# A change to a kernel

A Trainium2 kernel in Tile for eight cores. Each change is traced through the code before it is run; then its result is given, and at the end why.

## The inputs

From the reference program:

~~~python
D_MODEL = 1024
BATCH = 1
SEQ = 512
DEPTH = 2
MIX_WIDTH = D_MODEL
CONV_WIDTH = MIX_WIDTH // 2
ATT_WIDTH = MIX_WIDTH - CONV_WIDTH
HEAD_DIM = 64
N_ATT_HEADS = ATT_WIDTH // HEAD_DIM
N_CONV_GROUPS = CONV_WIDTH // HEAD_DIM
CONV_K = 3
N_MEM = 256
N_XHEADS = 4
XHEAD_DIM = D_MODEL // N_XHEADS
D_FF = 2816
Q_BLOCK = 128
EPS = 1e-6
IN_COLS = 3 * CONV_WIDTH + 3 * ATT_WIDTH + N_ATT_HEADS
SPLITS = [CONV_WIDTH, 2 * CONV_WIDTH, 3 * CONV_WIDTH,
          3 * CONV_WIDTH + ATT_WIDTH, 3 * CONV_WIDTH + 2 * ATT_WIDTH,
          3 * CONV_WIDTH + 3 * ATT_WIDTH]
N_A_LAYERS = DEPTH // 2
N_B_LAYERS = DEPTH - N_A_LAYERS
QB = 128
DA_HEAD_DIM = 64
DA_HEADS = D_MODEL // (2 * DA_HEAD_DIM)
DA_QK = DA_HEADS * 2 * DA_HEAD_DIM
DA_V = DA_HEADS * 2 * DA_HEAD_DIM
DA_IN = 2 * DA_QK + DA_V + DA_V
LAMBDA_INIT = tuple(0.8 - 0.6 * math.exp(-0.3 * l) for l in range(N_A_LAYERS))
SB_HEAD_DIM = 64
SB_HEADS = D_MODEL // SB_HEAD_DIM
SB_W = SB_HEADS * SB_HEAD_DIM
def setup_float32(seed=0):
    out = dict(first_inputs(seed))
    for name, value in second_inputs(seed + 1).items():
        if name != "x":
            out[name + "_2"] = value
    return out
def setup_float32(seed=0):
    import zlib
    import numpy as np
    out = dict(_drawn_inputs(seed))
    spreads = {}
    factors = {'g_xattn': 4.27,
     'a_norm_2': 3.448,
     'a_q_norm_2': 8.0,
     'a_k_norm_2': 6.895,
     'a_lq1_2': 3.239,
     'a_subln_2': 5.957,
     'kv_norm_2': 7.131,
     'b_norm_2': 7.203}
    for name, (base, spread) in spreads.items():
        noise = np.random.default_rng([zlib.crc32(name.encode()), seed]).standard_normal(out[name].shape)
        drawn = base * np.exp(spread * noise) if base else spread * noise
        out[name] = __import__('jax').numpy.asarray(drawn.astype(out[name].dtype))
    for name, factor in factors.items():
        out[name] = (out[name] * factor).astype(out[name].dtype)
    return out
def setup_inputs():
    return {k: jnp.asarray(v).astype(jnp.bfloat16) for k, v in setup_float32(0).items()}
~~~

## The kernel

This version passes the check below. Parts that the changes do not touch are left out, as marked.

~~~python
import heapq
import math
import numpy as np
import concourse.bass as bass
import concourse.tile as tile
from concourse import mybir
F32 = mybir.dt.float32
BF = mybir.dt.bfloat16
HF = mybir.dt.float16
ACT = mybir.ActivationFunctionType
ALU = mybir.AluOpType
AX = mybir.AxisListType
GROUPS = [list(range(8))]
ALLAX = ("core_a", "core_b", "hbm")
RB = 256
NB = 2
EPS = 1e-6
# ... lines 18 to 23 stand in the diff
    c3 = (None, None, ALLAX)
    return {
        "x": c3,
        "g_ffn1": v2, "g_mix": v2, "g_xattn": v2, "g_ffn2": v2,
# ... lines 28 to 31 left out
        "w_xq": (None, None, ("core_a", "core_b")),
    }
def _aliases():
    A = {"dgm0": ("y0", 1)}
    for b in "01":
        A.update({k + b: (t + b, n) for k, t, n in (
            ("dg0", "dg", 1), ("dg1", "mqT", 1), ("rby0", "rb", 1), ("rby1", "bs", 1), ("tmp", "cs", 1), ("xqT", "y", 1),
            ("sqb", "cs", 1), ("f", "sq", 1), ("fa", "th", 2), ("fin", "miney", 1))})
        A.update({"dsq%s0" % b: ("bs" + b, 1), "dsq%s1" % b: ("mqT" + b, 1)})
        A["rbo" + b] = ("dga%s1" % b, 1)
    return A
ALIASES = _aliases()
class Event:
    def __init__(self, n=1):
        self.n, self.t, self.waiters = n, 0, []
# ... lines 47 to 52 stand in the diff
        self.prev = eng
        self.clk[eng] = start + dur
        self.t = start + dur + hop
    def push(self, t, gen, parent, prio):
        heapq.heappush(self.heap, (t, prio, self.seq, gen, parent))
        self.seq += 1
    def set(self, ev):
        ev.n -= 1
        ev.t = max(ev.t, self.t)
        if ev.n == 0:
            for one in ev.waiters:
                self.push(ev.t, *one)
            ev.waiters = []
    def run(self):
        while self.heap:
# ... lines 68 to 71 left out
            except StopIteration:
                if parent is not None:
                    parent[1] = max(parent[1], self.t)
                    parent[2] -= 1
                    if parent[2] == 0:
                        self.push(parent[1], parent[0], parent[3], prio)
                continue
            t = self.t
            if isinstance(r, Event):
                if r.n <= 0:
                    self.push(max(t, r.t), gen, parent, prio)
                else:
                    r.waiters.append((gen, parent, prio))
            elif isinstance(r, list):
                p = [gen, t, len(r), parent]
                for g in r:
# ... lines 88 to 102 stand in the diff
    for v in ap.shape[1:]:
        n *= v
    return n
class Timed:
    def __init__(self, eng, name, d):
        self.eng, self.name, self.d = eng, name, d
    def __getattr__(self, attr):
# ... lines 110 to 112 left out
        def call(*a, **k):
            aps = [v for v in list(a) + list(k.values()) if hasattr(v, "shape")]
# ... lines 115 to 129 left out
        self.ready = Event()
class K:
    def __init__(self, tc, ins, outs):
        self.d = Driver()
        self.tc, self.nc, self.ins, self.outs = tc, TimedNC(tc.nc, self.d), ins, outs
# ... lines 135 to 137 left out
        self.ev = {}
        self.last_pe = None
        self.wt = {}
        self.pr = [0, 1]
        self.xkv = {}
    def event(self, *key, n=1):
        if key not in self.ev:
            self.ev[key] = Event(n)
        return self.ev[key]
    def set(self, *key, n=1):
        self.d.set(self.event(*key, n=n))
# ... lines 149 to 154 stand in the diff
    def pools(self, es):
        tc = self.tc
        self.c = es.enter_context(tc.sbuf_pool(name="const", bufs=1))
        self.w = es.enter_context(tc.sbuf_pool(name="wts", bufs=1))
# ... lines 159 to 168 stand in the diff
    def scr(self, b, i, off, n, dt=F32):
        size = 2 if dt != F32 else 4
        v = self.te[b][1 + i][:].rearrange("p r f -> p (r f)")
        return v[:, off // 4:(off + n * size + 3) // 4].bitcast(dt)[:, 0:n]
    def consts(self):
        nc, c, ins = self.nc, self.c, self.ins
        self.xr = c.tile([128, 4, 128], BF, name="xr")
        nc.sync.dma_start(out=self.xr[:], in_=ins["x"][0].rearrange("(t p) f -> p t f", p=128))
        eye = np.eye(128, dtype=np.float32)
        tri = np.tril(np.ones((128, 128), np.float32))
        stri = np.tril(np.ones((128, 128), np.float32), -1)
        half = 8
        inv = np.power(np.float32(500000.0), -np.arange(half, dtype=np.float32) / np.float32(half)).astype(np.float32)
        ang = (np.arange(512, dtype=np.float32)[:, None] * inv[None, :]).astype(np.float32)
        cs = np.stack([np.cos(ang), np.sin(ang)], 1).astype(np.float32)
        cs = cs.reshape(4, 128, 2, 8).transpose(1, 0, 2, 3).reshape(128, 64)
        self.tab_d = nc.inline_tensor(np.ascontiguousarray(np.concatenate([(1 - tri) * NEG, (1 - stri) * NEG, cs], 1).astype(np.float32)), name="ctab")
        eye_d = nc.inline_tensor(eye, name="eyetab")
        self.id32 = c.tile([128, 128], F32, name="id32")
        nc.scalar.dma_start(out=self.id32[:], in_=eye_d[:])
        g1 = c.tile([128, 2], BF, name="g1")
        nc.scalar.dma_start(out=g1[:], in_=ins["g_ffn1"][:, :].rearrange("l p -> p l"))
        self.idb = c.tile([128, 128], BF, name="idb")
        self.idh = c.tile([128, 128], HF, name="idh")
# ... lines 193 to 203 left out
        self.svr = c.tile([128, 4, 128], HF, name="svr")
# ... lines 205 to 227 left out
    def gains(self):
        nc, c, ins = self.nc, self.c, self.ins
# ... lines 230 to 239 left out
        for n in ["a_norm_2", "b_norm_2"]:
            nc.sync.dma_start(out=gb[:, col:col + 1], in_=ins[n][:, :].rearrange("l p -> p l"))
            self.gi[n] = col
            col += 1
        nc.sync.dma_start(out=gb[0:64, col:col + 2], in_=ins["g_att_out"][:, :].rearrange("l p -> p l"))
        nc.sync.dma_start(out=gb[64:128, col:col + 2], in_=ins["g_conv_out"][:, :].rearrange("l p -> p l"))
        self.gi["g_y"] = col
        self.ncol = col + 2
        self.cwb = c.tile([128, 2, 3], BF, name="cwb")
        nc.sync.dma_start(out=self.cwb[64:128], in_=ins["w_conv"][:, :, :].rearrange("l k p -> p l k"))
        self.bfb = c.tile([1, 2], BF, name="bfb")
        nc.sync.dma_start(out=self.bfb[:], in_=ins["b_f"][:, :].rearrange("l o -> o l"))
        self.gmb = c.tile([128, 2, 8], BF, name="gmb")
        for l in range(2):
            nc.sync.dma_start(out=self.gmb[:, l, :], in_=ins["g_mem"][l, :].rearrange("(k p) -> p k", p=128))
        self.drow = c.tile([1, 512], BF, name="drow")
        for i, n in enumerate(["a_q_norm_2", "a_k_norm_2", "a_lq1_2", "a_lk1_2", "a_lq2_2", "a_lk2_2"]):
            nc.sync.dma_start(out=self.drow[:, i * 64:(i + 1) * 64], in_=ins[n][:, :])
        nc.sync.dma_start(out=self.drow[:, 384:512], in_=ins["a_subln_2"][:, :])
    def gains_cast(self):
        nc, c = self.nc, self.c
        nc.vector.tensor_copy(self.gv[:, 2:self.ncol], self.gb[:, 2:self.ncol])
        self.gfa = c.tile([128, 1], F32, name="gfa")
# ... lines 263 to 269 left out
        nc.vector.tensor_copy(self.idh[:], self.id32[:])
        nc.vector.tensor_copy(self.mb[:], self.tab[:, 0:128])
        nc.vector.tensor_copy(self.mbs[:], self.tab[:, 128:256])
    def da_consts(self):
        nc, c = self.nc, self.c
        r = self.kT[0:1, :]
        row = self.ub[0:1, 0:400]
        nc.vector.tensor_copy(r, self.drow[:])
        nc.vector.memset(row, 0.0)
        nc.vector.tensor_scalar_mul(row[:, 0:64], r[:, 0:64], 0.125)
        nc.vector.tensor_scalar_mul(row[:, 64:128], r[:, 0:64], 0.125)
        nc.vector.tensor_copy(row[:, 128:192], r[:, 64:128])
        nc.vector.tensor_copy(row[:, 192:256], r[:, 64:128])
        nc.vector.tensor_scalar_mul(row[:, 256:384], r[:, 384:512], 0.5 * (1.0 - LI))
        nc.vector.tensor_mul(r[:, 0:64], r[:, 128:192], r[:, 192:256])
        nc.vector.tensor_mul(r[:, 64:128], r[:, 256:320], r[:, 320:384])
        sm = c.tile([1, 2], F32, name="lsm")
        nc.vector.tensor_reduce(sm[:], r[:, 0:128].rearrange("p (a b) -> p a b", a=2), axis=AX.X, op=ALU.add)
        nc.scalar.activation(sm[:], sm[:], ACT.Exp)
        nc.vector.scalar_tensor_tensor(row[:, 384:385], sm[:, 0:1], LI, sm[:, 1:2], op0=ALU.add, op1=ALU.subtract)
        yield PE
        ps = self.ps([128, 400])
        self.mm(ps[:], self.ones[0:1, :], row, True, True)
        self.dac = c.tile([128, 400], F32, name="dac")
        nc.vector.tensor_copy(self.dac[:], ps[:])
# ... lines 295 to 297 left out
    def buffers(self):
        g = self.g
        self.eh = [g.tile([128, 8, RB // 2], F32, name="eh%d" % b) for b in range(NB)]
        self.el = [g.tile([128, 8, RB // 2 + 4], F32, name="el%d" % b) for b in range(NB)]
        self.te = [[g.tile([128, 8, RB + 4], F32, name="te%d%d" % (b, k)) for k in range(3)] for b in range(NB)]
        self.tm = [[g.tile([128, RB], F32, name="tm%d%d" % (b, k)) for k in range(3)] for b in range(NB)]
        self.kT = g.tile([128, 512], F32, name="kT")
        self.vr = g.tile([128, 4, 64], F32, name="vr")
        self.ub = g.tile([128, 2 + 512], F32, name="ub")
        self.negc = g.tile([1, 512], F32, name="negc")
        self.nsem = 0
    def all_buffers(self):
        return [t[:] for t in self.eh + self.el + [t for ts in self.te for t in ts]]
    def allgather(self, out_ap, in_ap, pattern="R p f -> S p R f"):
        cc = self.cc
        r = cc.sems[self.nsem]
        self.nsem += 1
        inc = cc.remote_dma_broadcast_einops(out_ap, in_ap, remote_sem=r, repeat=pattern)
        cc.wait_inc(r, inc, acquire=[out_ap])
        d = self.d
        size = _free(in_ap) * (4 if in_ap.dtype == F32 else 2) * 1024
        d.clk["pool"] = max(d.t, d.clk["pool"]) + 50
        d.clk["dma"] = max(d.clk["pool"] + 260, d.clk["dma"]) + size * 2.9 / 1048.576
        return (d.clk["dma"] + 400,)
    def square(self, src, tag, scale=1.0):
        sq = self.st([128, RB], F32, tag)
        self.nc.scalar.activation(sq[:], src, ACT.Square, scale=scale)
        return sq
    def rstd(self, ms, k, tag, eps=False):
        rs = self.st([128, k], F32, "rs" + tag, 2)
# ... lines 328 to 331 left out
    def send_norm(self, b, gs, mode, final=False):
        print("EST", b, round(self.d.t), flush=True)
        return (yield from self.send_norm2(b, gs, mode, final))
    def send_norm2(self, b, gs, mode, final=False):
# ... lines 336 to 339 left out
        halves, arr = [], []
# ... lines 341 to 359 left out
        for i, sq in enumerate(sqs):
# ... lines 361 to 387 left out
    def bcast(self, dg, b, tag="rb"):
        ps = self.ps([128, RB], tag="sm", bufs=2)
        self.mm(ps[:], self.ones[:], dg[:].rearrange("p a b -> p (a b)"), True, True)
        rb = self.st([128, RB], F32, tag + str(b), 1)
# ... lines 392 to 399 left out
    def gate(self, dma):
        if self.last_pe is not None and self.d.t > 5000:
            self.tc.add_manual_dep(dma.ins, self.last_pe.ins.name, mybir.DependencyInfo(mybir.DependencyClass.Sync, mybir.DependencyReason.DATA), reason="weight pacing")
# ... lines 403 to 409 left out
        for i, (key, t0, fn) in enumerate(items):
# ... lines 411 to 440 left out
    def ld_wi(self, key):
        wi = self.w.tile([128, 8, 4, 128], BF, tag="gu", name="wi", bufs=2)
# ... lines 443 to 470 left out
        for dst, off in ((0, 1536), (64, 512), (128, 2048), (192, 1024), (320, 0), (384, 2560)):
# ... lines 472 to 489 left out
    def load_x(self):
        nc, ins = self.nc, self.ins
        for b in range(NB):
            xt = self.xT[b]
            ps = self.ps([128, RB], BF)
            for t in range(2):
                self.tr(ps[:, t * 128:(t + 1) * 128], self.xr[:, 2 * b + t, :], self.idb[:])
            nc.vector.tensor_copy(xt[:], ps[:])
    def ffn(self, n, l, two, b):
        nc = self.nc
        kts = [(128, lambda k, u: gu[:, k, u, 0:256:2]), (128, lambda k, u: gu[:, k, u, 1:256:2]), (96, lambda k, u: gu[:, k, u, 256:352])]
        ph = 2 if two else 1
        dt = BF if two else HF
        ev, arr, nm = yield from self.send_norm(b, [self.G("g_" + n, l)], "hl" if two else "h")
        yield arr[0]
# ... lines 505 to 526 stand in the diff
            nc.vector.scalar_tensor_tensor(th[0:m], th[0:m], 1.0, gs[0:m, 0, :], op0=ALU.add, op1=ALU.mult)
            if two:
                nc.vector.scalar_tensor_tensor(th[0:m], th[0:m], 0.5, gs[0:m, 1, :], op0=ALU.mult, op1=ALU.mult)
                yield 0
                nc.scalar.copy(tm[0:m, 0, :], th[0:m])
                yield 0
                nc.vector.tensor_sub(tm[0:m, 1, :], th[0:m], tm[0:m, 0, :])
# ... lines 534 to 545 stand in the diff
            yield ta[kt]
            yield PE
            for h in range(ph):
# ... lines 549 to 560 stand in the diff
    def recip(self, den, tag):
        rd = self.st([128, 1], F32, "rd" + tag, 2)
        self.nc.vector.reciprocal(rd[:], den[:])
        return rd
    def mix_att(self, l, b, t, qT, y):
        nc = self.nc
        q = 2 * b + t
        nk = (q + 1) * 128
        u = "%d%d" % (b, t)
        P = self.scr(b, 0, 2048 * t, nk)
        PT = self.scr(b, 0, 4096 + 2048 * t, nk)
        yield PE
# ... lines 573 to 579 stand in the diff
        nc.vector.tensor_scalar_mul(dg[:], self.id32[:], rd[:])
        yield PE
        pt = self.psS()
        for kb in range(q + 1):
            self.mm(pt[:, kb * 128:(kb + 1) * 128], P[:, kb * 128:(kb + 1) * 128], dg[:], True, True)
        nc.scalar.copy(PT, pt[:, 0:nk])
        yield PE
        o = self.ps([64, 128], tag="sm", bufs=2)
        for kb in range(q + 1):
            self.mm(o[:], self.vr[:, kb, :], PT[:, kb * 128:(kb + 1) * 128], kb == 0, kb == q)
        nc.vector.tensor_copy(y[0:64, t * 128:(t + 1) * 128], o[:])
        yield 0
    def mix(self, l, b):
        nc = self.nc
        ev, arr, nm = yield from self.send_norm(b, [self.G("g_mix", l)], "hl")
# ... lines 595 to 597 left out
        kT, ub, negc, cw = self.kT, self.ub, self.negc, self.cw
        c0 = b * RB
        qT = self.mq[b]
        cs = self.st([128, RB], F32, "cs%d" % b)
        bs = self.st([128, RB], F32, "bs%d" % b)
# ... lines 603 to 605 left out
        def forget():
            nc.vector.tensor_scalar(f[:], f[:], self.bf[:, l:l + 1], None, op0=ALU.add)
            a = self.st([1, RB], F32, "fa%d" % b)
            yield 0
            if b == 0:
                nc.scalar.preload_act_table_set("natural_log_exp_and_others")
            nc.scalar.activation(a[:], f[:], ACT.Abs)
            nc.scalar.activation(a[:], a[:], ACT.Exp, scale=-1.0)
            nc.scalar.activation(a[:], a[:], ACT.Ln, bias=1.0)
            yield 0
            nc.vector.scalar_tensor_tensor(f[:], f[:], 0.0, a[:], op0=ALU.min, op1=ALU.subtract)
            if b:
                yield self.event("mixk", l)
            nc.vector.tensor_tensor_scan(negc[:, c0:c0 + RB], self.ones[0:1, 0:1].to_broadcast([1, RB]), f[:],
# ... lines 620 to 626 stand in the diff
                for k in range(8):
                    self.mm(ps[:], wm[:, k, t * 128:(t + 1) * 128], ev[h][:, k, :], k == 0 and h == 0, k == 7 and h == 1)
# ... lines 629 to 653 stand in the diff
        if b == 0:
            self.set("mixk", l)
        self.set("done", ("wm", l), n=2)
        yield 0
        def conv():
            nc.vector.tensor_scalar_mul(y[64:128], ub[64:128, c0:c0 + RB], cw[64:128, l, 0:1])
            nc.vector.scalar_tensor_tensor(y[64:128], ub[64:128, c0 + 1:c0 + 1 + RB], cw[64:128, l, 1:2], y[64:128], op0=ALU.mult, op1=ALU.add)
            nc.vector.scalar_tensor_tensor(y[64:128], ub[64:128, c0 + 2:c0 + 2 + RB], cw[64:128, l, 2:3], y[64:128], op0=ALU.mult, op1=ALU.add)
            nc.vector.tensor_mul(y[64:128], y[64:128], bs[64:128])
            yield 0
        def wrap(t):
            yield from self.mix_att(l, b, t, qT, y)
# ... lines 666 to 669 left out
        sq = self.square(y[:], "sq%d" % b)
# ... lines 671 to 677 left out
        te = self.te[b][0][:]
        arr = self.allgather(te, m[:])
# ... lines 680 to 685 left out
        rs = self.rstd(ss[:], 4, "y%d" % b)
# ... lines 687 to 696 left out
        for gi in range(2):
            rb = self.bcast(dgs[gi], b, "rby%d" % gi)
# ... lines 699 to 701 left out
    def mem(self):
# ... lines 703 to 708 left out
        scr = self.st([128, 1024], F32, "own0")
# ... lines 710 to 725 left out
    def mem_kv(self, l):
# ... lines 727 to 734 left out
        kT = self.st([128, 2, 256], F32, "xkT%d" % l)
# ... lines 736 to 744 left out
        for m in range(2):
            yield PE
            ps = self.ps([128, 256])
            for k in range(8):
                for h in range(2):
                    self.mm(ps[:], mg[h][:, k, m * 128:(m + 1) * 128], wk[:, k, 1, :], k == 0 and h == 0, k == 7 and h == 1)
            nc.vector.tensor_scalar_mul(v[:, m, :], ps[:], self.rsm[:, m:m + 1])
            yield 0
        self.xkv[l] = (kT, v)
        self.set("done", ("wkv", l))
        self.set("xkv", l)
    def xattn(self, l, b):
        nc = self.nc
        u = "x%d" % b
        ev, arr, nm = yield from self.send_norm(b, [self.G("g_xattn", l)], "hl")
        yield arr[0]
        yield self.event("w", ("wq", l))
        yield self.event("xkv", l)
# ... lines 763 to 768 stand in the diff
            for h in range(2):
                for k in range(8):
                    self.mm(ps[:, m, :], wq[:, k, m * 128:(m + 1) * 128], ev[h][:, k, bass.ds(par, 128)], k == 0 and h == 0, k == 7 and h == 1)
                if m == 0 and h == 0:
                    yield arr[1]
                    yield PE
        yield nm.ready
        rbo = self.st([128, 128], F32, "rbo%d" % b)
        nc.vector.tensor_copy(rbo[:], nm.rb[:, bass.ds((self.vpid % 2) * 128, 128)])
# ... lines 778 to 790 stand in the diff
        nc.vector.tensor_scalar_mul(dga[:], self.id32[:], rd[:])
        yield PE
        pt = self.psS()
        for kb in range(2):
            self.mm(pt[:, kb * 128:(kb + 1) * 128], P[:, kb * 128:(kb + 1) * 128], dga[:], True, True)
# ... lines 796 to 798 left out
        for m in range(2):
            for kb in range(2):
                self.mm(o[:, m, :], v[:, kb, m * 128:(m + 1) * 128], PT[:, kb * 128:(kb + 1) * 128], kb == 0, kb == 1)
        m32 = self.st([128, RB + 4], F32, "miney%d" % b)
        mine = m32[:, 0:RB].bitcast(BF).rearrange("p (h m f) -> p h m f", h=2, m=2)
# ... lines 804 to 806 left out
        arr = self.allgather(oe, m32[:, 0:RB])
# ... lines 808 to 810 left out
        oev = oe.bitcast(BF)
        yield PE
        ps = self.ps([128, RB])
        for hd in range(4):
            for m in range(2):
                for h in range(2):
                    self.mm(ps[:].rearrange("p (a f) -> p a f", a=2), wo[:, hd * 2 + m, :], oev[:, 2 * hd:2 * hd + 2, (h * 2 + m) * 128:(h * 2 + m + 1) * 128], hd == 0 and m == 0 and h == 0, hd == 3 and m == 1 and h == 1)
        nc.vector.tensor_add(self.x(b), self.x(b), ps[:])
        self.set("done", ("wo", "xo", l), n=2)
    def diff_att(self, b, t, z, mine):
        nc = self.nc
        q = 2 * b + t
        nk = (q + 1) * 128
        u = "%d%d" % (b, t)
        kT = self.kT
        def gate():
            th = self.st([128, 128], F32, "dth" + u)
            nc.scalar.activation(th[:], z[:, 384:512], ACT.Tanh, scale=0.5)
            yield 0
            nc.vector.scalar_tensor_tensor(th[:], th[:], 1.0, z[:, 384:512], op0=ALU.add, op1=ALU.mult)
            nc.vector.tensor_mul(th[:], th[:], self.dac[:, 256:384])
            nonlocal gth
            gth = th
        gth = None
        vr = self.vr[:].rearrange("p a c -> p (a c)").bitcast(HF).rearrange("p (a c) -> p a c", a=4)
        yield 0
        sq = self.st([128, 256], F32, "dsq" + u)
        nc.scalar.activation(sq[:], z[:, 0:256], ACT.Square, scale=0.125)
# ... lines 839 to 841 left out
        nc.vector.tensor_reduce(ss[:], sq[:].rearrange("p (a d) -> p a d", a=4), axis=AX.X, op=ALU.add)
        rs = self.rstd(ss[:], 4, "d" + u, True)
        yield 0
        nc.vector.tensor_mul(z4, z4, rs[:].unsqueeze(2).to_broadcast([128, 4, 64]))
        nc.vector.tensor_mul(z[:, 0:256], z[:, 0:256], self.dac[:, 0:256])
        t1, t2 = z4[:, :, 0:8], z4[:, :, 8:16]
        cos = self.rope[:, q, 0:1, :].to_broadcast([128, 4, 8])
        sin = self.rope[:, q, 1:2, :].to_broadcast([128, 4, 8])
        ra = self.st([128, 4, 4, 8], F32, "ra%d" % b)
        nc.vector.tensor_mul(ra[:, 0], t1, cos)
        nc.vector.tensor_mul(ra[:, 1], t2, sin)
        nc.vector.tensor_mul(ra[:, 2], t1, sin)
        nc.vector.tensor_mul(ra[:, 3], t2, cos)
        nc.vector.tensor_sub(t1, ra[:, 0], ra[:, 1])
        nc.vector.tensor_add(t2, ra[:, 2], ra[:, 3])
        nc.scalar.copy(vr[:, q, :], z[:, 256:384])
        yield PE
        tp = self.ps([128, 2, 128])
        for j in range(2):
            self.tr(tp[:, j, :], z[:, j * 128:(j + 1) * 128], self.id32[:])
        qT = self.st([128, 128], F32, "dga" + u)
        nc.scalar.copy(qT[:], tp[:, 0, :])
        nc.vector.tensor_copy(kT[:, q * 128:(q + 1) * 128], tp[:, 1, :])
        yield 0
        self.set("dk", q)
        self.d.push(self.d.t + 1000, gate(), None, self.pr[b])
        if q:
            yield self.event("dk", q - 1)
        Ps, dens = [], []
        for c in range(2):
            yield PE
            S = self.psS()
            self.mm(S[:, 0:nk], qT[c * 64:c * 64 + 64, :], kT[c * 64:c * 64 + 64, 0:nk], True, False)
# ... lines 875 to 881 stand in the diff
        nc.scalar.activation(Ps[1], Ps[1], ACT.Copy, scale=r1[:])
        yield 0
        A = self.scr(b, t, 4096, nk, HF)
        nc.vector.scalar_tensor_tensor(A, Ps[0], r0[:], Ps[1], op0=ALU.mult, op1=ALU.subtract)
        yield PE
        at = self.psS(HF)
        for kb in range(q + 1):
            self.tr(at[:, kb * 128:(kb + 1) * 128], A[:, kb * 128:(kb + 1) * 128], self.idh[:])
        AT = self.scr(b, t, 5120, nk, HF)
        nc.scalar.copy(AT, at[:, 0:nk])
        yield PE
        o = self.ps([128, 128], tag="sm", bufs=2)
        for kb in range(q + 1):
            self.mm(o[:], AT[:, kb * 128:(kb + 1) * 128], vr[:, kb, :], kb == 0, kb == q)
        oq = self.st([128, 128], F32, "oq" + u)
        os_ = self.st([128, 1], F32, "os" + u)
        nc.scalar.activation(oq[:], o[:], ACT.Square, accum_out=os_[:], scale=128.0 ** -0.5)
        nc.vector.tensor_mul(oq[:], o[:], gth[:])
        ro = self.rstd(os_[:], 1, "o" + u, True)
        yield 0
        nc.vector.tensor_scalar_mul(oq[:], oq[:], ro[:])
        yield PE
        ot = self.ps([128, 128], tag="sm", bufs=2)
        self.tr(ot[:], oq[:], self.id32[:])
        nc.vector.tensor_copy(mine[:, t * 128:(t + 1) * 128], ot[:])
        yield 0
    def diff(self, b):
        nc = self.nc
        ev, arr, nm = yield from self.send_norm(b, [self.gfa[:]], "hl", final=True)
        m32 = self.st([128, RB + 4], F32, "miney%d" % b)
        mine = m32[:, 0:RB // 2].bitcast(HF)
        r12 = self.st([128, 2], F32, "r12%d" % b)
        scaled, kids = Event(), Event(2)
        def scales():
            yield nm.ready
            r1, ss = nm.rs, nm.ss
# ... lines 918 to 920 left out
            r2 = self.rstd(s2[:], 2, "b%d" % b, True)
            yield 0
            nc.vector.tensor_mul(r12[:], r1[:], r2[:])
# ... lines 924 to 936 stand in the diff
                for k in range(8):
                    self.mm(ps[:], ev[h][:, k, t * 128:(t + 1) * 128], wi[:, k].rearrange("p u c -> p (u c)"), k == 0 and h == 0, k == 7 and h == 1)
# ... lines 939 to 948 stand in the diff
        arr = self.allgather(oe, m32[:, 0:RB // 2])
        oev = oe.bitcast(HF)
        yield arr
        yield self.event("w", ("wo", "diff", 0))
        wo = self.wt["wo", "diff", 0]
        yield PE
        ps = self.ps([128, RB])
        for k in range(8):
            self.mm(ps[:], wo[:, k, :], oev[:, k, :], k == 0, k == 7)
        nc.vector.tensor_add(self.x(b), self.x(b), ps[:])
        self.set("done", ("wo", "diff", 0), n=2)
    def sb_att(self, b, t, hd, qT, th, mine):
        nc = self.nc
        q = 2 * b + t
        nk = (q + 1) * 128
        lo, hi = hd * 64, hd * 64 + 64
        skT, svr = self.skT, self.svr
        i = 4 * hd + 2 * b + t
        off = (0, 1600, 4800, 0, 0, 1600, 4800, 0)[i]
        buf, which = ((0, 0), (0, 0), (0, 0), (0, 1), (1, 0), (1, 0), (1, 0), (1, 1))[i]
        nb = self.scr(buf, which, off, nk + 1)
        A = self.scr(buf, which, off + 4 * nk + 4, nk, HF)
        AT = self.scr(buf, which, off + 6 * nk + 4, nk, HF)
        yield PE
        S = self.psS()
        self.mm(S[:, 0:nk], qT[lo:hi, t * 128:(t + 1) * 128], skT[lo:hi, 0:nk], True, False)
        self.mm(S[:, nk - 128:nk], self.idb[:], self.mbs[:], False, True)
        nc.scalar.activation(nb[:, 0:nk], S[:, 0:nk], ACT.Sigmoid, scale=-1.0)
        yield 0
        nc.vector.memset(nb[:, nk:nk + 1], 1.0)
        nc.vector.tensor_tensor_scan(nb[:, 0:nk][:, ::-1], nb[:, 0:nk][:, ::-1], self.zero[:, 0:1].to_broadcast([128, nk]), 1.0, op0=ALU.mult, op1=ALU.add)
        nc.vector.tensor_sub(A, nb[:, 1:nk + 1], nb[:, 0:nk])
        yield PE
        at = self.psS(HF)
        for kb in range(q + 1):
            self.tr(at[:, kb * 128:(kb + 1) * 128], A[:, kb * 128:(kb + 1) * 128], self.idh[:])
        nc.scalar.copy(AT, at[:, 0:nk])
        yield PE
        o = self.ps([128, 128], tag="sm", bufs=2)
        for kb in range(q + 1):
            self.mm(o[lo:hi, :], svr[:, kb, lo:hi], AT[:, kb * 128:(kb + 1) * 128], kb == 0, kb == q)
        nc.vector.scalar_tensor_tensor(mine[lo:hi, t * 128:(t + 1) * 128], o[lo:hi, :], 0.5, th[lo:hi, t * 128:(t + 1) * 128], op0=ALU.mult, op1=ALU.mult)
        yield 0
    def sb(self, b):
        nc = self.nc
        ev, arr, nm = yield from self.send_norm(b, [self.G("kv_norm_2"), self.G("b_norm_2")], "hh")
        yield arr[0]
        yield self.event("w", ("gu", "sb", 0))
        wi = self.wt["gu", "sb", 0]
# ... lines 998 to 1023 stand in the diff
        yield 0
        if b == 0:
            self.set("sbk")
        else:
            yield self.event("sbk")
        self.set("done", ("gu", "sb", 0), n=2)
        m32 = self.st([128, RB + 4], F32, "miney%d" % b)
        mine = m32[:, 0:RB // 2].bitcast(HF)
        yield [self.sb_att(b, t, hd, qT, th, mine) for t in range(2) for hd in range(2)]
        oe = self.te[b][0][:, :, 0:RB // 2]
        arr = self.allgather(oe, m32[:, 0:RB // 2])
        oev = oe.bitcast(HF)
        yield arr
        yield self.event("w", ("wo", "sb", 0))
        wo = self.wt["wo", "sb", 0]
        fin = self.st([128, 2, 128], BF, "fin%d" % b)
# ... lines 1040 to 1064 left out
        self.pr[b] = PRIO[b]
# ... lines 1066 to 1068 left out
    def build(self):
        d = self.d
        G = [("gu", "ffn1", 0), ("gu", "ffn2", 0), ("gu", "ffn1", 1), ("gu", "ffn2", 1), ("gu", "diff", 0), ("gu", "sb", 0)]
# ... lines 1072 to 1096 left out
~~~

## The check

Each version is built for the chip and then run in the instruction-level simulator with its race detector on. The run must end, and the outputs must be finite and agree with the reference within bounds. A version can fail by a data race, a semaphore race, a deadlock, NaN or inf, wrong values, a read of memory that it has not written, or a refusal by the build. The simulator fills memory that was never written with NaN and refuses most reads of bytes that still belong to an earlier tile. Tile gives a tile its slot at its first write; tiles of one tag take their slots in the order in which the code first writes them, while other ready work may be reordered; a deadlock over slots is found when the kernel is built.

## Change 1, to the kernel above

~~~diff
--- before.py
+++ after.py
@@ -18,6 +18,7 @@
 LI = 0.8 - 0.6 * math.exp(0.0)
 NEG = -30000.0
 PE = "pe"
+BANK = "bank"
 PRIO = (1, 1)
 def input_shard_spec():
     v2 = (None, ALLAX)
@@ -47,6 +48,7 @@
 class Driver:
     def __init__(self):
         self.heap, self.seq, self.t, self.prev = [], 0, 0, None
+        self.banks, self.bank_waiters = 4, []
         self.clk = {"pe": 0, "dve": 0, "act": 0, "pool": 0, "dma": 0}
     def op(self, eng, dur, hop=180):
         start = max(self.t - (120 if eng == self.prev else 0), self.clk[eng])
@@ -88,15 +90,27 @@
                     self.push(t, g, p, prio)
             elif isinstance(r, tuple):
                 self.push(max(t, r[0]), gen, parent, prio)
+            elif r is BANK:
+                if self.banks:
+                    self.banks -= 1
+                    self.push(t, gen, parent, prio)
+                else:
+                    self.bank_waiters.append((gen, parent, prio))
             elif isinstance(r, str) and r != PE:
                 self.push(t, gen, parent, int(r))
             elif r is PE:
                 self.push(t, self.at_pe(gen), parent, prio)
             else:
                 self.push(t + r, gen, parent, prio)
+    def release(self):
+        if self.bank_waiters:
+            self.bank_waiters.sort(key=lambda w: w[2])
+            self.push(self.t, *self.bank_waiters.pop(0))
+        else:
+            self.banks += 1
     def at_pe(self, gen):
         while self.clk["pe"] > self.t + 50:
-            yield (self.clk["pe"] - 40,)
+            yield (self.clk["pe"] + 5,)
         yield from gen
 def _free(ap):
     n = 1
@@ -149,6 +163,9 @@
     def mm(self, out, lhsT, rhs, start, stop):
         self.d.op("pe", max(_free(rhs) * 0.52 * (2 if rhs.dtype == F32 else 1), 35), 0 if not stop else 250)
         self.last_pe = self.nc.tensor.matmul(out, lhsT, rhs, start=start, stop=stop)
+    def spawn(self, gen, b):
+        self.d.push(self.d.t, gen, None, self.pr[b])
+        self.d.t = self.d.clk["pe"]
     def tr(self, out, in_, ident):
         self.d.op("pe", 70)
         self.last_pe = self.nc.tensor.transpose(out, in_, ident)
@@ -159,10 +176,10 @@
         self.s = es.enter_context(tc.sbuf_pool(name="work", bufs=1))
         self.g = es.enter_context(tc.sbuf_pool(name="gath", bufs=1))
         self.p = es.enter_context(tc.psum_pool(name="ps", bufs=1))
-    def ps(self, shape, dt=F32, tag="mm", bufs=3):
+    def ps(self, shape, dt=F32, tag="mm", bufs=6):
         return self.p.tile(shape, dt, tag=tag, name=tag, bufs=bufs)
     def psS(self, dt=F32):
-        return self.p.tile([128, 512], dt, tag="S", name="S", bufs=3)
+        return self.p.tile([128, 512], dt, tag="mm", name="mm", bufs=6)
     def st(self, shape, dt, tag, bufs=1):
         tag, bufs = ALIASES.get(tag, (tag, bufs))
         return self.s.tile(shape, dt, tag=tag, name=tag, bufs=bufs)
@@ -505,22 +522,12 @@
         yield self.event("w", ("gu", n, l))
         gu = self.wt["gu", n, l]
         tv, ta = [], []
-        for kt, (m, wf) in enumerate(kts):
-            tm32 = self.tm[b][kt][:, 0:ph * RB // 2]
-            tm = tm32.bitcast(dt).rearrange("p (h f) -> p h f", h=ph)
-            yield PE
-            ps = self.ps([128, 2, RB])
-            for u in range(2):
-                for h in range(ph):
-                    for k in range(8):
-                        self.mm(ps[0:m, u, :], wf(k, u), ev[h][:, k, :], k == 0 and h == 0, k == 7 and h == ph - 1)
-                    if two and not (u and h):
-                        yield arr[h if kt == 0 else 0]
-                        yield PE
+        def evac(kt, m, ps, tm32, tm):
             yield nm.ready
             rb = nm.rb
             gs = self.st([128, 2, RB], F32, "gs%d" % b, 2)
             nc.vector.tensor_mul(gs[0:m], ps[0:m], rb[0:m].unsqueeze(1).to_broadcast([m, 2, RB]))
+            self.d.release()
             th = self.st([128, RB], F32, "th%d" % b, 2)
             nc.scalar.activation(th[0:m], gs[0:m, 0, :], ACT.Tanh, scale=0.5)
             yield 0
@@ -534,12 +541,31 @@
             else:
                 nc.vector.scalar_tensor_tensor(tm[0:m, 0, :], th[0:m], 0.5, gs[0:m, 1, :], op0=ALU.mult, op1=ALU.mult)
             te = self.te[b][kt][:, :, 0:ph * RB // 2]
-            ta.append(self.allgather(te, tm32))
-            tv.append(te.bitcast(dt))
+            arrival = self.allgather(te, tm32)
+            tv[kt] = te.bitcast(dt)
+            yield arrival
+            self.d.set(ta[kt])
+        for kt, (m, wf) in enumerate(kts):
+            tm32 = self.tm[b][kt][:, 0:ph * RB // 2]
+            tm = tm32.bitcast(dt).rearrange("p (h f) -> p h f", h=ph)
+            yield BANK
+            yield PE
+            ps = self.ps([128, 2, RB])
+            for u in range(2):
+                for h in range(ph):
+                    for k in range(8):
+                        self.mm(ps[0:m, u, :], wf(k, u), ev[h][:, k, :], k == 0 and h == 0, k == 7 and h == ph - 1)
+                    if two and not (u and h):
+                        yield arr[h if kt == 0 else 0]
+                        yield PE
+            ta.append(Event())
+            tv.append(None)
+            self.spawn(evac(kt, m, ps, tm32, tm), b)
         self.set("done", ("gu", n, l), n=2)
         yield ta[0]
         yield self.event("w", ("dn", n, l))
         dn = self.wt["dn", n, l]
+        yield BANK
         ps = self.ps([128, RB])
         for kt in range(3):
             m = kts[kt][0]
@@ -549,12 +575,12 @@
                 for r in range(8):
                     self.mm(ps[:], dn[0:m, r, kt, :], tv[kt][0:m, r, h * RB:(h + 1) * RB], r == 0 and kt == 0 and h == 0, r == 7 and kt == 2 and h == ph - 1)
         nc.vector.scalar_tensor_tensor(self.x(b), ps[:], 0.5, self.x(b), op0=ALU.mult, op1=ALU.add)
+        self.d.release()
         self.set("done", ("dn", n, l), n=2)
     def softmax(self, S, nk, tag, P):
         nc = self.nc
         nm = self.st([128, 1], F32, "nm" + tag, 2)
         nc.vector.tensor_reduce(nm[:], S, axis=AX.X, op=ALU.max, negate=True)
-        yield 0
         den = self.st([128, 1], F32, "den" + tag, 2)
         nc.scalar.activation(P, S, ACT.Exp, bias=nm[:], accum_out=den[:])
         return den
@@ -573,7 +599,7 @@
         S = self.psS()
         self.mm(S[:, 0:nk], qT[:, t * 128:(t + 1) * 128], self.kT[0:65, 0:nk], True, False)
         self.mm(S[:, nk - 128:nk], self.idb[:], self.mb[:], False, True)
-        den = yield from self.softmax(S[:, 0:nk], nk, u, P)
+        den = self.softmax(S[:, 0:nk], nk, u, P)
         yield 0
         rd = self.recip(den, u)
         dg = self.st([128, 128], F32, "dga" + u)
@@ -620,7 +646,28 @@
                                          0.0 if b == 0 else negc[:, c0 - 1:c0], op0=ALU.mult, op1=ALU.subtract)
             nc.vector.tensor_copy(kT[64:65, c0:c0 + RB], negc[:, c0:c0 + RB])
             self.d.set(fready)
+        zev, zps, zdone = [Event(), Event(), Event()], [None] * 3, Event()
+        def evac():
+            for t in (2, 0, 1):
+                yield zev[t]
+                yield nm.ready
+                rb, ps = nm.rb, zps[t]
+                if t == 0:
+                    nc.vector.scalar_tensor_tensor(qT[0:64, :], ps[0:64, :], 0.125, rb[0:64, :], op0=ALU.mult, op1=ALU.mult)
+                    nc.vector.tensor_mul(cs[64:128], ps[64:128, :], rb[64:128, :])
+                elif t == 1:
+                    nc.vector.tensor_mul(kT[0:64, c0:c0 + RB], ps[0:64, :], rb[0:64, :])
+                    nc.vector.tensor_mul(cs[64:128], ps[64:128, :], cs[64:128])
+                    nc.vector.tensor_mul(ub[64:128, 2 + c0:2 + c0 + RB], cs[64:128], rb[64:128, :])
+                else:
+                    nc.vector.tensor_mul(f[:], ps[0:1, :], rb[0:1, :])
+                    self.d.push(self.d.t, forget(), None, self.pr[b])
+                    nc.vector.tensor_mul(bs[64:128], ps[64:128, :], rb[64:128, :])
+                self.d.release()
+            self.d.set(zdone)
+        self.spawn(evac(), b)
         for t in (2, 0, 1):
+            yield BANK
             yield PE
             ps = self.ps([128, RB])
             for h in range(2):
@@ -629,25 +676,17 @@
                 if t == 2 and h == 0:
                     yield arr[1]
                     yield PE
-            yield nm.ready
-            rb, rs = nm.rb, nm.rs
-            if t == 0:
-                nc.vector.scalar_tensor_tensor(qT[0:64, :], ps[0:64, :], 0.125, rb[0:64, :], op0=ALU.mult, op1=ALU.mult)
-                nc.vector.tensor_mul(cs[64:128], ps[64:128, :], rb[64:128, :])
-            elif t == 1:
-                nc.vector.tensor_mul(kT[0:64, c0:c0 + RB], ps[0:64, :], rb[0:64, :])
-                nc.vector.tensor_mul(cs[64:128], ps[64:128, :], cs[64:128])
-                nc.vector.tensor_mul(ub[64:128, 2 + c0:2 + c0 + RB], cs[64:128], rb[64:128, :])
-            else:
-                nc.vector.tensor_mul(f[:], ps[0:1, :], rb[0:1, :])
-                self.d.push(self.d.t, forget(), None, self.pr[b])
-                nc.vector.tensor_mul(bs[64:128], ps[64:128, :], rb[64:128, :])
+            zps[t] = ps
+            self.d.set(zev[t])
+            self.d.t = self.d.clk["pe"]
         yield PE
         ps = self.ps([128, 2, 64], tag="sm", bufs=2)
         for t in range(2):
             for h in range(2):
                 for k in range(8):
                     self.mm(ps[:, t, :], ev[h][:, k, t * 128:(t + 1) * 128], wm[:, k, 384:448], k == 0 and h == 0, k == 7 and h == 1)
+        yield zdone
+        rs = nm.rs
         for t in range(2):
             nc.vector.tensor_scalar_mul(self.vr[:, 2 * b + t, :], ps[:, t, :], rs[:, t:t + 1])
         yield fready
@@ -763,6 +802,7 @@
         wq = self.wt["wq", l]
         kT, v = self.xkv[l]
         par = (self.ppid % 2) * 128
+        yield BANK
         yield PE
         ps = self.ps([128, 2, 128])
         for m in range(2):
@@ -778,13 +818,14 @@
         self.set("done", ("wq", l), n=2)
         qT = self.st([128, 2, 128], F32, "xqT%d" % b)
         nc.vector.scalar_tensor_tensor(qT[:], ps[:], 1.0 / 16, rbo[:].unsqueeze(1).to_broadcast([128, 2, 128]), op0=ALU.mult, op1=ALU.mult)
+        self.d.release()
         yield PE
         S = self.psS()
         for m in range(2):
             self.mm(S[:, 0:256], qT[:, m, :], kT[:, m, :], m == 0, m == 1)
         P = self.scr(b, 0, 0, 256)
         PT = self.scr(b, 0, 4096, 256)
-        den = yield from self.softmax(S[:, 0:256], 256, u, P)
+        den = self.softmax(S[:, 0:256], 256, u, P)
         yield 0
         rd = self.recip(den, u)
         dga = self.st([128, 128], F32, "dga%d0" % b)
@@ -875,7 +916,7 @@
             self.mm(S[:, nk - 128:nk], self.idb[:], self.mb[:], False, True)
             P = self.scr(b, t, 2048 * c, nk)
             Ps.append(P)
-            dens.append((yield from self.softmax(S[:, 0:nk], nk, u + str(c), P)))
+            dens.append((self.softmax(S[:, 0:nk], nk, u + str(c), P)))
         yield 0
         r0, r1 = self.recip(dens[0], u + "0"), self.recip(dens[1], u + "1")
         nc.vector.tensor_mul(r1[:], r1[:], self.dac[:, 384:385])
@@ -924,13 +965,18 @@
             self.d.set(scaled)
             nc.vector.scalar_tensor_tensor(self.x(b), self.x(b), self.G("g_final"), nm.rb[:], op0=ALU.mult, op1=ALU.mult)
         self.d.push(self.d.t, scales(), None, self.pr[b])
-        def kid(t, z):
+        def kid(t, ps):
+            yield scaled
+            z = self.st([128, 512], F32, "gs%d" % b, 2)
+            nc.scalar.activation(z[:], ps[:], ACT.Copy, scale=r12[:, t:t + 1])
+            self.d.release()
             yield from self.diff_att(b, t, z, mine)
             self.d.set(kids)
         yield arr[0]
         yield self.event("w", ("gu", "diff", 0))
         wi = self.wt["gu", "diff", 0]
         for t in range(2):
+            yield BANK
             yield PE
             ps = self.ps([128, 512])
             for h in range(2):
@@ -939,10 +985,7 @@
                 if h == 0:
                     yield arr[1]
                     yield PE
-            yield scaled
-            z = self.st([128, 512], F32, "gs%d" % b, 2)
-            nc.scalar.activation(z[:], ps[:], ACT.Copy, scale=r12[:, t:t + 1])
-            self.d.push(self.d.t, kid(t, z), None, self.pr[b])
+            self.spawn(kid(t, ps), b)
         self.set("done", ("gu", "diff", 0), n=2)
         yield kids
         oe = self.te[b][0][:, :, 0:RB // 2]
@@ -998,26 +1041,34 @@
         skT, svr = self.skT, self.svr
         qT = self.st([128, RB], HF, "sqT%d" % b)
         gs = self.st([128, RB], F32, "bs%d" % b)
-        for u, h in ((0, 0), (2, 1), (3, 1)):
-            yield arr[h]
-            yield PE
-            ps = self.ps([128, RB])
-            for k in range(8):
-                self.mm(ps[:], wi[:, k, u, :], ev[h][:, k, :], k == 0, k == 7)
+        zdone = Event(3)
+        def evac(u, ps):
             yield nm.ready
-            rb, rs = nm.rb, nm.rs
+            rb = nm.rb
             if u == 0:
                 nc.vector.tensor_mul(skT[:, b * RB:(b + 1) * RB], ps[:], rb[:])
             elif u == 2:
                 nc.vector.scalar_tensor_tensor(qT[:], ps[:], 0.125, rb[:], op0=ALU.mult, op1=ALU.mult)
             else:
                 nc.vector.tensor_mul(gs[:], ps[:], rb[:])
+            self.d.release()
+            self.d.set(zdone)
+        for u, h in ((0, 0), (2, 1), (3, 1)):
+            yield arr[h]
+            yield BANK
+            yield PE
+            ps = self.ps([128, RB])
+            for k in range(8):
+                self.mm(ps[:], wi[:, k, u, :], ev[h][:, k, :], k == 0, k == 7)
+            self.spawn(evac(u, ps), b)
         for t in range(2):
             yield PE
             ps = self.ps([128, 128], tag="sm", bufs=2)
             for k in range(8):
                 self.mm(ps[:], ev[0][:, k, t * 128:(t + 1) * 128], wi[:, k, 1, :], k == 0, k == 7)
-            nc.vector.tensor_scalar_mul(svr[:, 2 * b + t, :], ps[:], rs[:, t:t + 1])
+            yield nm.ready
+            nc.vector.tensor_scalar_mul(svr[:, 2 * b + t, :], ps[:], nm.rs[:, t:t + 1])
+        yield zdone
         th = self.st([128, RB], F32, "th%d" % b, 2)
         nc.scalar.activation(th[:], gs[:], ACT.Tanh, scale=0.5)
         nc.vector.scalar_tensor_tensor(th[:], th[:], 1.0, gs[:], op0=ALU.add, op1=ALU.mult)
~~~

### Trace

1. The hunks, in order.
   - `BANK` is a new yield token, `Driver` gets a count `banks` of 4 with waiters, and `release()` hands a bank on or increments the count. `at_pe` resumes at `clk["pe"] + 5` instead of `- 40`.
   - `spawn` pushes a generator and sets `d.t` back to the PE clock.
   - PSUM tags: `mm` goes from 3 to 6 buffers, and `psS` moves from tag `S` (3) into `mm`.
   - `ffn`: evacuation moves into `evac(kt, ...)`, and `ta` now holds Events.
   - `softmax` loses its yield and becomes a plain function; three callers change.
   - `mix`: `evac` with `zev`, `zps`, `zdone`. The `sm` tile is written before `yield zdone`.
   - `xattn`, `diff` and `sb` take BANK. The `diff` kid makes `z`. `sb` spawns three evacuations.

2. PSUM space. Before, 3 + 3 + 2 = 8 banks; now 6 (`mm`) + 2 (`sm`) = 8. The widest `mm` tile is `[128, 512]` or `[128, 2, 256]` fp32, 2048 bytes, one bank. The HF and BF tiles are smaller. The Trainium skill gives 8 banks of 2 KiB per partition, so the pool fits exactly.

3. Driver mechanics. `r is BANK` is tested before the generic string branch, so `int("bank")` is never reached. With `banks` = 4, trips one to four decrement it to 0. The fifth waiter is stored as `(gen, parent, prio)`, and `release` passes it to `push(self.t, *...)`, whose signature is `(t, gen, parent, prio)`. The count is not raised in that case, so the bank is transferred, not duplicated. `at_pe`: after resuming at clk + 5, `clk > t + 50` is false unless PE work was added meanwhile, so the loop ends.

4. Can the Python driver starve on BANK? Takers and releases pair as follows.
   - `ffn`: three from `yield BANK` in the loop, each released after `tensor_mul(gs...)`, and one for the down product, released after the update of x.
   - `mix`: three, released in `evac`.
   - `xattn`: one. `diff`: two, in the kids. `sb`: three, in `evac`.

   Each holder waits only for `arr`, `nm.ready`, `scaled`, `zev` or `ta`. `bcast`, printed, takes an `sm` tile and no BANK. A down-product holder waits for `ta[1]` and `ta[2]`, whose evacuations already hold their banks. No holder waits for another BANK, so the count always drains.

5. Can slots of tag `mm` form a cycle? Tiles held across a yield number at most 4. The unguarded printed ones (`psS`, `load_x`, `da_consts`, `mem_kv`, `tp` in `diff_att`, the output products of `xattn` and `diff`) write and read with no yield between. The lost yield in `softmax` matters here: S is now filled, reduced and exponentiated in one stretch. So 4 held plus 1 transient is at most 5 of 6. When a new tile is first written, some slot has its last reader already emitted. The output product of `mix` and the last one of `sb` are left out; one spare slot covers a single such hold.

6. Tag `sm`, 2 buffers. Can both be held while `bcast` needs one? In `mix`, tile A0 for b=0 is written and then `yield zdone` holds it; A1 for b=1 can do likewise. `zdone` follows `nm.ready`, which follows a `bcast` tile. In the code B0 could thus stand between A0's write and its read. The real dependence of `tensor_scalar_mul(self.vr..., ps, rs)` is on A0 and `rs`, not on `rb`. The statistics product likely precedes `arr[1]`, as the four extra columns of `el` suggest. Furthermore A0 is emitted after three passes of 16 matmuls, about 48 × 133 ns = 6.4 µs, by which time `nm.ready` should be set. The code that fills `nm.rs` is left out; nothing printed closes a cycle.

7. `sb` has the same shape: `yield nm.ready` between an `sm` write and its read, one per b. Its reader needs `nm.rs` only, and it stands after three products and both arrivals. The answer of step 6 carries over.

8. `ffn` scratch. `gs` and `th` have 2 buffers, but three evacuations may be alive. If all wake on one `nm.ready`, the order is gs0, th0, gs1, th1, gs2, th2, and only then the remaining work of kt0. The slot of gs2 waits for the readers of gs0, which depend on th0 and gs0 alone. That is a wait on ready work, which may be reordered, not a cycle. `tm` is separate per kt, and `tv[kt]` is filled before `ta[kt]` is set, so the consumer `yield ta[kt]` sees it.

9. `mix` order. `evac` goes 2, 0, 1, as before: `cs = ps * rb` at t=0, then `ps * cs` and `* rb` at t=1. `zps[t] = ps` precedes `set(zev[t])`. `conv`, attention and `mixk` all come after `zdone` and `fready`, so `kT`, `ub`, `bs` and `qT` are written by then. `rs` is assigned again from `nm.rs` after `zdone`.

10. `sb`: `Event(3)` meets three `set(zdone)`. `gs`, `skT` and `qT` are read only after `yield zdone`, and `sbk` is set after it. Every printed read of the removed local `rs` now says `nm.rs`.

11. `diff`: does `gth` exist when `tensor_mul(oq[:], o[:], gth[:])` runs, with fewer yields? `gate` is pushed at +1000. Each c costs matmul, reduce and Exp, over a microsecond with hops, and the later AT copy sits behind the Tanh on the ACT clock. So `gate` resumes first. The event `dk` is weak: q=3 waits only for `dk` 2, which q=2 sets before it waits for `dk` 1. That holds only while b=0 leads. b=0 starts first, and `bank_waiters` sorts stably with equal priorities, so the lead should remain.

12. Remote overwrites. A peer can refill `eh`/`el` only after receiving this core's later gathers. In `ffn` it needs all three `te` parts, each depending on all matmuls of its kt. Spawning therefore opens no early overwrite. The attention scratch of `mix`, `xattn` and `diff` in `te[b][1]` and `te[b][2]` precedes the sends, as before.

13. Bank conflicts: each tile has its own bank, so a spawned DVE read and PE's next tile lie in different banks. The Trainium skill says different banks run clean. Operands of the moved instructions are unchanged, with at most one PSUM input each.

14. Weighing: no fault is certain. The residual risks are a slot cycle through `sm` (step 6) and emission order between the two halves (step 11). The riskiest new access is the late read of the `sm` tile after `yield zdone`; `rs = nm.rs` is its only other operand. The forecast is a pass, with a build-time deadlock as the likeliest failure.

Verdict before the run: it passes the check (chance of passing: 73 in 100).

### Result

The version deadlocked.

~~~text
concourse.bass_interp.DeadlockException: Deadlock detected!
Tile gs0_1706 (needed by I-1707, InstTensorTensor from kernel.py::134) is waiting for a slot of tag 'gs0' (without tag= or offset=, a tile's tag is its name) of pool 'work' (bufs=2); all of that tag's slots are held by gs0_1698, gs0_1702.
If the tiles on a line above must be live at the same time, raise bufs= for their tag or give some of them another tag.
Core 0, ins I-1709, InstActivation from kernel.py::134 deadlocked waiting for instruction I-1707, InstTensorTensor from kernel.py::134 to complete in instruction I-1709
Core 0, ins I-1710, InstTensorReduce from kernel.py::134 deadlocked waiting for instruction I-1707, InstTensorTensor from kernel.py::134 to start in instruction I-1710
Core 0, ins I-1732, InstRemoteDMABroadcastHostgenTriggerAnt from kernel.py::332 deadlocked waiting for instruction I-1731, InstTensorScalarPtr from kernel.py::134 to complete in instruction I-1732
Core 0, ins I-1732, InstRemoteDMABroadcastHostgenTriggerAnt from kernel.py::332 deadlocked waiting for instruction I-1712, InstTensorTensor from kernel.py::134 to start in instruction I-1732
Core 0, ins I-1733, InstRemoteWaitInc from kernel.py::333 deadlocked waiting for instruction I-1732, InstRemoteDMABroadcastHostgenTriggerAnt from kernel.py::332 to complete in instruction I-1733
~~~

## Trying a fix

Tag gs0 has bufs=2, held by gs0_1698 and gs0_1702; I-1707 wants a third tile, gs0_1706, while I-1710 and I-1732 stand behind it. Change 1 caused this in `ffn` by spawning three `evac` generators. All can wake on one `nm.ready`; each writes `gs` and `th`, issues Tanh and meets `yield 0` before its `scalar_tensor_tensor` reads `gs`. The third write thus precedes the first tile's last read, so step 8's hope of reordering fails. `th` has the same count. The third evacuation must wait until the first has emitted its last reads; an event supplies that without more SBUF, whose left-out totals are unknown. Tag `sm` also has 2 buffers: `mix` holds a tile over `zdone`, `sb` over `nm.ready`. Those waits move before the writes.

~~~diff
--- before.py
+++ after.py
@@ -523,6 +523,9 @@
         gu = self.wt["gu", n, l]
         tv, ta = [], []
+        used = [Event(), Event(), Event()]
         def evac(kt, m, ps, tm32, tm):
             yield nm.ready
+            if kt == 2:
+                yield used[0]
             rb = nm.rb
             gs = self.st([128, 2, RB], F32, "gs%d" % b, 2)
@@ -542,4 +545,5 @@
                 nc.vector.scalar_tensor_tensor(tm[0:m, 0, :], th[0:m], 0.5, gs[0:m, 1, :], op0=ALU.mult, op1=ALU.mult)
             te = self.te[b][kt][:, :, 0:ph * RB // 2]
+            self.d.set(used[kt])
             arrival = self.allgather(te, tm32)
             tv[kt] = te.bitcast(dt)
@@ -680,4 +684,5 @@
             self.d.set(zev[t])
             self.d.t = self.d.clk["pe"]
+        yield zdone
         yield PE
         ps = self.ps([128, 2, 64], tag="sm", bufs=2)
@@ -686,5 +691,4 @@
                 for k in range(8):
                     self.mm(ps[:, t, :], ev[h][:, k, t * 128:(t + 1) * 128], wm[:, k, 384:448], k == 0 and h == 0, k == 7 and h == 1)
-        yield zdone
         rs = nm.rs
         for t in range(2):
@@ -1062,4 +1066,5 @@
                 self.mm(ps[:], wi[:, k, u, :], ev[h][:, k, :], k == 0, k == 7)
             self.spawn(evac(u, ps), b)
+        yield nm.ready
         for t in range(2):
             yield PE
@@ -1067,5 +1072,4 @@
             for k in range(8):
                 self.mm(ps[:], ev[0][:, k, t * 128:(t + 1) * 128], wi[:, k, 1, :], k == 0, k == 7)
-            yield nm.ready
             nc.vector.tensor_scalar_mul(svr[:, 2 * b + t, :], ps[:], nm.rs[:, t:t + 1])
         yield zdone
~~~

At most two `gs` and two `th` tiles of a half now await readers when a third is written. The third evacuation keeps its bank longer, but the first needs neither `BANK` nor a third slot, so no wait circle arises and no memory is added. The `sm` tiles are read without a yield between. What remains is a later fault that the early deadlock hid: left-out holders of `mm`, or the order of the halves in `diff`. Chance of passing: 74 in 100.

The patched version passed the check.

The run confirms that the build gets past the `gs0` wait and the outputs pass; the patched version was not run on a chip. The patch cures the fault; the evacuation of kt 2 may no longer begin until that of kt 0 has emitted its reads, while the products of kt 2 are issued as before. The `sm` moves, not tested alone, issue the value products only after `zdone` in `mix` and `nm.ready` in `sb`; no run showed an `sm` fault. A third slot each for `gs` and `th` is another place to mend, if space allows.

## Why change 1 failed

The rule that decides the case: where an engine issues in the written order, as under `tc.manual_schedule`, a write that waits for a slot also holds the later work of its own engine, so a read that frees the slot must not be emitted behind it there. The message supplies this with its "to start" entry for a Vector reduction. The blocked `tensor_mul` and the `scalar_tensor_tensor` reads of `gs` are all `nc.vector` instructions.

Before the change, one kt ran through its `allgather` before the next wrote `gs`, so two slots were enough.

On a chip. The build stops while the instructions are being ordered, so no program exists and nothing reaches a chip.

The trace in hindsight. Step 8 failed. It wrote the fatal order, "gs0, th0, gs1, th1, gs2, th2, and only then the remaining work of kt0", then closed it with "a wait on ready work, which may be reordered, not a cycle". It assumed, without checking, that the releasing reads could pass the blocked `tensor_mul`. `yield BANK` admits four holders, so it does not limit `evac` to two; the patched version adds that limit with `used[0]`.

Step 14 then dropped this place and ranked the `sm` read and the `diff` order as the remaining risks. Its "likeliest failure" of a build-time deadlock had the right kind, but the tag was another one. Step 4 argued only that the Python driver drains; it says nothing of SBUF slots.

To carry over. When a serial loop body becomes several spawned generators that wake on one event, count the live tiles per tag against `bufs`. If the read that frees a slot is emitted later on the same engine as the write that needs it, do not rely on reordering to save it.
